# A change to a kernel

A Trainium2 kernel in Tile. Each change is traced through the code before it is run; then its result is given, and at the end why.

## The reference

~~~python
import numpy as np
def setup_inputs():
    batch, heads, seq, dim = (8, 12, 1024, 64)
    return {'Q': np.random.randn(batch, heads, seq, dim).astype(np.float32), 'K': np.random.randn(batch, heads, seq, dim).astype(np.float32), 'V': np.random.randn(batch, heads, seq, dim).astype(np.float32), 'stride': 64}
def reference(Q: np.ndarray, K: np.ndarray, V: np.ndarray, stride: int) -> np.ndarray:
    batch, heads, seq, dim = Q.shape
    scale = 1.0 / np.sqrt(dim)
    result = np.zeros_like(V)
    for i in range(seq):
        attend_positions = np.arange(0, seq, stride)
        q = Q[:, :, i:i + 1, :].copy()
        k = K[:, :, attend_positions, :].copy()
        v = V[:, :, attend_positions, :].copy()
        scores = np.einsum('bhqd,bhkd->bhqk', q, k) * scale
        weights = np.exp(scores - np.max(scores, axis=-1, keepdims=True))
        weights = weights / (np.sum(weights, axis=-1, keepdims=True) + 1e-10)
        result[:, :, i, :] = np.einsum('bhqk,bhkd->bhqd', weights, v)[:, :, 0, :]
    return result.astype(np.float32)
import numpy as _np_drawn
_drawn = setup_inputs
def setup_inputs():
    _np_drawn.random.seed(228257001)
    return _drawn()
~~~

## The kernel

This version passes the check below.

~~~python
import dataclasses
import math
from contextlib import ExitStack
import concourse.bass as bass
import concourse.tile as tile
from concourse import bass_utils, mybir
from concourse._compat import with_exitstack
FP32 = mybir.dt.float32
BF16 = mybir.dt.bfloat16
I16 = mybir.dt.int16
I32 = mybir.dt.int32
AF = mybir.ActivationFunctionType
ALU = mybir.AluOpType
def _ap_with(ap: bass.AP, new_ap, extra_offset: int = 0) -> bass.AP:
    return dataclasses.replace(
        ap, ap=[list(p) for p in new_ap], offset=ap.offset + extra_offset
    )
def _copy(nc, out: bass.AP, in_: bass.AP):
    sides = [
        mybir.BassSymbolicTensorAccessPattern(
            ap=side.ap, dtype=side.dtype, bass_ap=side,
            is_dma=True, for_custom_bir_dma=True,
        )
        for side in (in_, out)
    ]
    return nc.sync.add_instruction(
        mybir.InstDMACopy(
            name=nc.get_next_instruction_name(), engine=mybir.EngineType.SP,
            ins=sides[:1], outs=sides[1:], queue="qSPDynamicHW",
            mode="Copy",
        )
    )
class Program:
    ENGINES = ("PE", "DVE", "ACT", "POOL", "SP")
    def __init__(self, nc, tc):
        self.nc, self.tc, self.ops = nc, tc, []
        self.writer, self.readers = {}, {}
    def op(self, engine, fn, reads=(), writes=(), after=(), lane=None, gate=None, gates=(), looped=False, last=False):
        i = len(self.ops)
        deps, own = set(after), set()
        for k in reads:
            deps.add(self.writer.get(k))
            own.add(self.writer.get(k))
        for k in writes:
            deps.update(self.readers.get(k, ()))
            deps.add(self.writer.get(k))
            own.add(self.writer.get(k))
        deps.discard(None)
        for k in reads:
            self.readers.setdefault(k, []).append(i)
        for k in writes:
            self.writer[k], self.readers[k] = i, []
        self.ops.append(dict(
            engine=engine, fn=fn, lane=lane or engine, deps=deps, own=own,
            gate=gate, gates=gates, last=last, looped=looped or engine == "PE",
        ))
        return i
    def plan(self):
        known = {e: {} for e in self.ENGINES}
        before = {e: {} for e in self.ENGINES}
        signals = set()
        carriers = {}
        for i, o in enumerate(self.ops):
            if o["gate"]:
                carriers.setdefault(o["gate"], []).append(i)
        def learn(e, d):
            for k, v in self.ops[d]["done"].items():
                known[e][k] = max(known[e].get(k, -1), v)
        for i, o in enumerate(self.ops):
            e, waits, gate_waits = o["engine"], [], list(o["gates"])
            for gate, n in o["gates"]:
                assert carriers[gate][n - 1] < i, (i, gate, n)
                learn(e, carriers[gate][n - 1])
            for d in sorted(o["deps"], reverse=True):
                p = self.ops[d]
                if p["lane"] == e and (e == "PE" or d not in o["own"]):
                    continue
                if known[e].get(p["lane"], -1) >= d:
                    continue
                assert not o["looped"], ("needs more gates", i, e, d, p["lane"])
                while d is not None and self.ops[d]["gate"]:
                    later = (j for j in range(d + 1, i) if self.ops[j]["lane"] == p["lane"])
                    d = next(later, None)
                if d is None:
                    d = self.ops.index(p)
                    gate_waits.append((p["gate"], carriers[p["gate"]].index(d) + 1))
                else:
                    waits.append(d)
                learn(e, d)
            o["waits"], o["gates"] = waits, gate_waits
            signals.update(waits)
            done = dict(known[e])
            if o["lane"] == e:
                for k, v in before[e].items():
                    done[k] = max(done.get(k, -1), v)
                before[e] = done
            done[o["lane"]] = i
            o["done"] = done
        counts = {}
        for i, o in enumerate(self.ops):
            transfer = o["lane"] != o["engine"]
            o["step"] = 16 if transfer else int(i in signals or o["engine"] == "PE" or o["last"])
            if o["gate"]:
                assert not transfer and i not in signals, (i, o)
                o["step"] = 0
            assert o["step"] or o["gate"] or not o["looped"], (i, o)
            if o["step"]:
                counts[o["lane"]] = counts.get(o["lane"], 0) + o["step"]
            o["count"] = counts.get(o["lane"], 0)
        return counts, list(carriers)
    def emit(self, loops):
        nc = self.nc
        engines = {
            "PE": nc.tensor, "DVE": nc.vector, "ACT": nc.scalar,
            "POOL": nc.gpsimd, "SP": nc.sync,
        }
        counts, names = self.plan()
        sems = {lane: nc.alloc_semaphore(f"at_{lane}") for lane in counts}
        gates = {name: nc.alloc_semaphore(f"gate_{name}") for name in names}
        with self.tc.tile_critical(no_gpsimd_drain=True):
            for e in ("ACT", "DVE", "POOL"):
                engines[e].addr_align(128, max_nops=0)
            for o in self.ops:
                if o["looped"]:
                    continue
                for gate, n in o["gates"]:
                    engines[o["engine"]].wait_ge(gates[gate], n)
                for d in o["waits"]:
                    p = self.ops[d]
                    engines[o["engine"]].wait_ge(sems[p["lane"]], p["count"])
                r = o["fn"]()
                if o["gate"]:
                    r.then_inc(gates[o["gate"]], 1)
                elif o["step"]:
                    r.then_inc(sems[o["lane"]], o["step"])
            nc.sync.wait_ge(sems["POOL"], counts["POOL"])
            for loop in loops:
                loop(sems, gates)
        stores = [(sems[lane], n) for lane, n in counts.items() if lane.startswith("out")]
        return stores, [*sems.values(), *gates.values()]
@with_exitstack
def kernel_body(
    ctx: ExitStack,
    tc: tile.TileContext,
    Q: bass.AP,
    K: bass.AP,
    V: bass.AP,
    stride: int,
    out: bass.AP,
):
    nc = tc.nc
    B, H, S, D = Q.shape
    NK = S // stride
    scale = 1.0 / math.sqrt(D)
    P = 128
    HG = 4
    NG = B * H // HG
    NC = NG // 2
    SD = S * D
    KW = P + NK
    TURN = 4
    ROUNDS = 8
    assert B * H == NG * HG and S == 1024 and D == 64 and NK == 16 and NG % TURN == NG % ROUNDS == 0
    QBUFS = 10
    OBUFS = 8
    sb = ctx.enter_context(tc.tile_pool(name="sb", bufs=1))
    ps = ctx.enter_context(tc.tile_pool(name="ps", bufs=1, space=bass.MemoryType.PSUM))
    edge = sb.tile([P, 32], FP32, name="edge")
    k_raw = sb.tile([P, NC, D], FP32, name="k_raw")
    v_raw = sb.tile([P, NC, D], FP32, name="v_raw")
    k_bf = sb.tile([P, NC, D], BF16, name="k_bf")
    identity = sb.tile([P, P], BF16, name="identity")
    qn = [sb.tile([P, 32 * D], FP32, name=f"qn{i}") for i in range(QBUFS)]
    qb = [sb.tile([P, 32 * D], BF16, name=f"qb{i}") for i in range(2)]
    out_all = [sb.tile([P, 2, 4, 8, D], FP32, name=f"out_sb{i}") for i in range(OBUFS // 2)]
    out_sb = [out_all[i // 2][:, i % 2] for i in range(OBUFS)]
    qt = [sb.tile([P, 32 * D], BF16, name=f"qt{i}") for i in range(2)]
    rec = [sb.tile([P, 8, 4], FP32, name=f"rec{i}") for i in range(2)]
    w_all = sb.tile([P, 2, 8, P], BF16, name="w_all")
    v_all = sb.tile([P, 4, 4 * D + 4], BF16, name="v_all")
    w_bufs, v_bufs = [w_all[:, i] for i in range(2)], [v_all[:, i] for i in range(4)]
    k_t = sb.tile([P, NG + 1, 2, KW], BF16, name="k_t")
    k_r = sb.tile([P, NC, D], BF16, name="k_r")
    v_bf = sb.tile([P, NC, D], BF16, name="v_bf")
    v_rep = sb.tile([P, NC, 2, D], BF16, name="v_rep")
    perm_v = sb.tile([P, 2, 2, 2, 2, NK], BF16, name="perm_v")
    s_sel = sb.tile([P, 4], BF16, name="s_sel")
    mask = sb.tile([P, 4, D], BF16, name="mask")
    sc_ps = [ps.tile([P, 512], FP32, name=f"sc{i}") for i in range(2)]
    o_ps = [ps.tile([P, 3, 512], FP32, name=f"o{i}") for i in range(2)]
    prog = Program(nc, tc)
    op = prog.op
    stored = {}
    blocks = ((0, 3), (3, 2), (5, 3))
    def load(g):
        n = 32
        op("SP", lambda: _copy(
            nc, qn[g % QBUFS],
            _ap_with(Q, [[HG * SD // n, n], [1, HG * SD // n]], g * HG * SD),
        ), writes=[f"qn{g % QBUFS}{h}" for h in range(2)], lane=f"q{g % QBUFS}")
    kv_src = [[stride * D, P], [2 * HG * SD, NC], [1, D]]
    def load_rows(name, tile_, src, lane):
        op("SP", lambda: nc.sync.dma_start(tile_, _ap_with(src, kv_src)),
           writes=[name], lane=lane)
    load_rows("k_raw", k_raw, K, f"out{OBUFS - 2}")
    load(0)
    load_rows("v_raw", v_raw, V, f"out{OBUFS - 1}")
    for g in range(1, QBUFS):
        load(g)
    op("POOL", lambda: nc.gpsimd.memset(identity, 0.0), writes=["identity"])
    op("POOL", lambda: nc.gpsimd.affine_select(
        out=identity, in_=identity, compare_op=ALU.not_equal, fill=1.0, base=0,
        pattern=[[-1, P]], channel_multiplier=1,
    ), reads=["identity"], writes=["identity"])
    id_v = identity.rearrange("p (c b a k) -> p c b a k", c=2, b=2, a=2)
    for c in range(2):
        for a in range(2):
            op("POOL", lambda c=c, a=a: nc.gpsimd.tensor_copy(
                out=perm_v[:, c, a],
                in_=id_v[:, c, :, a].unsqueeze(2).to_broadcast([P, 2, 2, NK]),
            ), reads=["identity"], writes=[f"perm{c}{a}"])
    op("DVE", lambda: nc.vector.memset(k_t, 0.0),
       writes=[f"k_t{m}{c}{s}" for m in range(2) for c in range(2) for s in range(4)],
       gate="scaled")
    op("DVE", lambda: nc.vector.memset(w_all, 0.0),
       writes=[f"w{i}{a}" for i in range(2) for a in range(2)], gate="scaled")
    op("DVE", lambda: nc.vector.tensor_reduce(
        out=s_sel, in_=identity.rearrange("p (h s k) -> p s h k", h=2, s=4),
        op=ALU.max, axis=mybir.AxisListType.XY,
    ), reads=["identity"], writes=["s_sel"])
    op("POOL", lambda: nc.gpsimd.tensor_copy(
        out=v_all[:, :, 4 * D :], in_=s_sel.unsqueeze(1).to_broadcast([P, 4, 4])
    ), reads=["s_sel"], writes=["ones"])
    op("POOL", lambda: nc.gpsimd.tensor_copy(
        out=mask, in_=s_sel.unsqueeze(2).to_broadcast([P, 4, D])
    ), reads=["s_sel"], writes=["mask"])
    halves = (slice(0, 4), slice(4, NC))
    def key_rows(m):
        part = halves[m]
        op("ACT", lambda: nc.scalar.copy(k_bf[:, part], k_raw[:, part]),
           reads=["k_raw"], writes=[f"k_bf{m}"])
        op("DVE", lambda: nc.vector.transpose(
            k_r[:, part].rearrange("p n d -> p (n d)").bitcast(I32),
            k_bf[:, part].rearrange("p n d -> p (n d)").bitcast(I32),
        ), reads=[f"k_bf{m}"], writes=[f"k_r{m}"])
    def keys(m, c, s):
        part = halves[m]
        src, dst, col = 32 * (2 * c + s % 2), 32 * (2 * (s % 2) + s // 2), NK + 32 * s
        e, fn = (
            ("DVE", nc.vector.tensor_copy) if m else
            ("POOL", nc.gpsimd.tensor_copy) if s >= 2 else ("ACT", nc.scalar.copy)
        )
        op(e, lambda: fn(
            k_t[dst : dst + 32, 2 * part.start + c : 2 * part.stop : 2, :, col : col + NK],
            k_r[src : src + 32, part].rearrange(
                "p n (a k f) -> p a n f k", a=2, f=2
            )[:, s // 2],
        ), reads=[f"k_r{m}"] + ["mask", "turn"] * (e == "POOL"),
           writes=[f"k_t{m}{c}{s}"] + ["turn"] * (e == "POOL"), gate="copied" if (m, c, s) == (0, 1, 1) else None)
    def value_sums(n):
        rows = o_ps[n][:, 0:2, 0 : NC // 2 * D].rearrange("p c (n d) -> p c n d", d=D)
        for c in range(2):
            r = nc.tensor.matmul(
                rows[:, c], lhsT=perm_v[:, c].rearrange("p a b e k -> p (a b e k)"),
                rhs=v_bf[:, 6 * n : 6 * n + 6], start=True, stop=True,
            )
        return r
    def value_rows(n):
        op("PE", None, reads=["v_bf"] + [f"perm{c}{a}" for c in range(2) for a in range(2)],
           writes=[f"o{n}"], gates=[("masked", 1)], gate="out")
        rows = o_ps[n][:, 0:2, 0 : NC // 2 * D].rearrange("p c (n d) -> p c n d", d=D)
        op("DVE", lambda: nc.vector.tensor_copy(
            out=v_rep[:, 6 * n : 6 * n + 6].rearrange("p n c d -> p c n d"), in_=rows
        ), reads=[f"o{n}"], writes=[f"v_rep{n}"], gates=[("out", n + 1)])
    def values(g):
        v = v_bufs[g % 4]
        op("POOL", lambda: nc.gpsimd.tensor_tensor(
            out=v[:, 0 : 4 * D].rearrange("p (s d) -> p s d", s=4), in0=mask,
            in1=v_rep[:, g // 2, g % 2].unsqueeze(1).to_broadcast([P, 4, D]),
            op=ALU.mult,
        ), reads=["mask", "v_rep0", "v_rep1"], writes=[f"v{g % 4}"], gate="masked")
    half = 16 * D
    def cast(g):
        q, b = qn[g % QBUFS], qb[g % 2]
        op("ACT", lambda: nc.scalar.copy(b[:, half:], q[:, half:]),
           reads=[f"qn{g % QBUFS}1"], writes=[f"qb{g % 2}1"])
        op("POOL", lambda: nc.gpsimd.tensor_copy(out=b[:, 0:half], in_=q[:, 0:half]),
           reads=[f"qn{g % QBUFS}0"] + [f"qb{g % 2}1"] * (g >= 2) + ["turn"] * (g < 2),
           writes=[f"qb{g % 2}0"] + ["turn"] * (g < 2), gate="cast")
    def turn_over(g):
        return nc.vector.transpose(qt[g % 2].bitcast(I32), qb[g % 2].bitcast(I32))
    def transpose(g):
        k_in = {0: "00", 1: "01"}.get(g)
        op("DVE", lambda: turn_over(g),
           reads=[f"qb{g % 2}0", f"qb{g % 2}1"] + [f"k_t{k_in}{s}" for s in range(4) if k_in],
           writes=[f"qt{g % 2}"], gate="turned", gates=[("cast", g + 1)], looped=g >= 2)
    def scores(g):
        s = g % 2
        op("PE", None,
           reads=[f"qt{g % 2}"] + [f"k_t{int(min(g, NG - 1) >= 8)}{g % 2}{i}" for i in range(4)],
           writes=[f"sc{s}0", f"sc{s}1"], gates=[("turned", g + 1)])
        if g == NG:
            return
        sc, w = sc_ps[s], w_bufs[g % 2]
        for a in range(2):
            wa = w[64 * a : 64 * a + 64]
            op("ACT", lambda a=a, wa=wa: nc.scalar.activation(
                out=_ap_with(wa, [wa.ap[0], [P, 8], [1, 2], [2, 32]], extra_offset=64 * a),
                in_=sc[64 * a : 64 * a + 64].rearrange("p (t x q) -> p t x q", t=8, x=2),
                func=AF.Exp, bias=0.0, scale=scale,
            ), reads=[f"sc{s}{a}"], writes=[f"w{g % 2}{a}"], gate="raised" if a else None,
               after=[stored[g - OBUFS]] if a and g >= OBUFS else [])
    def parts(g, c):
        i0, n = blocks[c]
        r = rec[g % 2][:, i0 : i0 + n]
        o = o_ps[(3 * g + c) % 2][:, 0:n, 0 : 4 * D].rearrange("p i (s d) -> p i s d", s=4)
        to = out_sb[g % OBUFS][:, :, i0 : i0 + n].rearrange("p s i d -> p i s d")
        return r, o, to, r.unsqueeze(3).to_broadcast([P, n, 4, D])
    def outputs(g, c):
        t = (3 * g + c) % 2
        o_key, to_key = f"o{(3 * g + c) % 2}", f"out{g % OBUFS}{c}"
        op("PE", None, reads=[f"w{g % 2}0", f"w{g % 2}1", f"v{g % 4}", "ones"], writes=[o_key],
           gates=[
               [("raised", g + 1), ("masked", g + 2), ("scaled", 2 * g + 2)],
               [("copied", g + 1)], [("scaled", 2 * g + 3)],
           ][c], gate="out")
        r, o, to, by = parts(g, c)
        r_key = f"rec{g % 2}{c}"
        sums = op("DVE", None, reads=[o_key], writes=[r_key], gates=[("out", 3 * g + c + 3)],
                  gate="own" if c < 2 else None, looped=True)
        if c < 2:
            op("DVE", None, reads=[o_key, r_key], writes=[to_key], gate="scaled",
               gates=[("own", 2 * g + c + 1)], looped=True)
        else:
            op("ACT", lambda: nc.scalar.copy(to, o), reads=[o_key], writes=[to_key, f"copy{g}"],
               after=[sums])
            op("POOL", lambda: nc.gpsimd.tensor_tensor(out=to, in0=to, in1=by, op=ALU.mult),
               reads=[to_key, r_key], writes=[to_key], last=g == NG - 1)
    def send(g, n):
        o = out_sb[g % OBUFS]
        return _copy(
            nc,
            _ap_with(out, [[16 * D, P], [2 * SD, 2 * n], [1, 16 * D]], g * HG * SD),
            _ap_with(o, [o.ap[0], [1, 1], [1, 32 * n * D]]),
        )
    def store(g, n):
        both = range(g, g + n)
        sent = op("SP", lambda: send(g, n), lane=f"out{g % OBUFS}",
                  reads=[f"out{i % OBUFS}{c}" for i in both for c in range(3)])
        stored.update((i, sent) for i in both)
    key_rows(0)
    key_rows(1)
    for s in range(4):
        keys(0, 0, s)
    for s in range(4):
        keys(1, 0, s)
    cast(0)
    transpose(0)
    for s in range(4):
        keys(0, 1, s)
    for s in range(4):
        keys(1, 1, s)
    scores(0)
    cast(1)
    op("POOL", lambda: nc.gpsimd.tensor_copy(out=v_bf, in_=v_raw), reads=["v_raw"],
       writes=["v_bf"], gate="masked")
    value_rows(0)
    transpose(1)
    value_rows(1)
    values(0)
    values(1)
    cast(2)
    for g in range(NG):
        transpose(g + 2)
        if g + 3 < NG:
            cast(g + 3)
        elif g + 1 < NG:
            op("POOL", lambda: nc.gpsimd.nop(), reads=[f"out{(g - 1) % OBUFS}2"], gate="cast")
        if g + 2 < NG:
            values(g + 2)
        scores(g + 1)
        for c in range(3):
            outputs(g, c)
        if g + 1 < NG:
            op("ACT", lambda: nc.scalar.nop(), reads=[f"copy{g}"], gate="copied")
        if g + QBUFS < NG:
            load(g + QBUFS)
        if g < NG - QBUFS or g == NG - 2:
            store(g, 1)
        elif g % 2 and g < NG - 2:
            store(g - 1, 2)
    def dve_stream(sems, gates):
        dve = nc.vector
        with dve.Fori(0, NG // ROUNDS):
            for j in range(ROUNDS):
                dve.wait_ge(gates["cast"], j + 3)
                turn_over(j).then_inc(gates["turned"], 1)
                for c in range(3):
                    r, o, to, by = parts(j, c)
                    dve.wait_ge(gates["out"], 3 * j + c + 3)
                    sums = dve.reciprocal(r, o_ps[(3 * j + c) % 2][:, 0 : blocks[c][1], 4 * D : 4 * D + 4])
                    if c == 2:
                        sums.then_inc(sems["DVE"], 1)
                        continue
                    sums.then_inc(gates["own"], 1)
                    dve.wait_ge(gates["own"], 2 * j + c + 1)
                    dve.tensor_tensor(out=to, in0=o, in1=by, op=ALU.mult).then_inc(gates["scaled"], 1)
            for name, n in (("cast", 1), ("out", 3), ("own", 2)):
                dve.sem_inc(gates[name], -n * ROUNDS)
    def pe_stream(sems, gates):
        pe = nc.tensor
        def score_products(g, k):
            for e in range(2):
                for f in range(2):
                    r = pe.matmul(
                        sc_ps[g % 2], lhsT=k_t[:, k, f, NK * (1 - e) : NK * (1 - e) + P],
                        rhs=_ap_with(
                            qt[g % 2], [qt[g % 2].ap[0], [D, 8], [16 * D, 2], [2, 32]],
                            extra_offset=8 * D * e + f,
                        ),
                        start=e + f == 0, stop=e + f == 2,
                    )
            r.then_inc(sems["PE"], 1)
        pe.wait_ge(gates["turned"], 1)
        score_products(0, 0)
        pe.wait_ge(gates["masked"], 1)
        for n in range(2):
            value_sums(n).then_inc(gates["out"], 1)
        with pe.Fori(0, NG // TURN) as turn:
            for j in range(TURN):
                pe.wait_ge(gates["turned"], j + 2)
                score_products(j + 1, turn * TURN + (j + 1))
                for c, (i0, n) in enumerate(blocks):
                    if c == 0:
                        pe.wait_ge(gates["raised"], j + 1)
                        pe.wait_ge(gates["masked"], j + 2)
                    if c == 1:
                        pe.wait_ge(gates["copied"], j + 1)
                    else:
                        pe.wait_ge(gates["scaled"], 2 * j + 2 + c // 2)
                    for i in range(n):
                        r = pe.matmul(
                            o_ps[(3 * j + c) % 2][:, i, 0 : 4 * D + 4],
                            lhsT=w_bufs[j % 2][:, i0 + i], rhs=v_bufs[j % 4],
                            start=True, stop=True,
                        )
                    r.then_inc(gates["out"], 1)
            for name, n in (("turned", 1), ("raised", 1), ("masked", 1), ("scaled", 2), ("copied", 1)):
                pe.sem_inc(gates[name], -n * TURN)
    pending, sems = prog.emit([dve_stream, pe_stream])
    with tc.tile_critical(sync_engine=mybir.EngineType.Pool, no_gpsimd_drain=True) as landed:
        for sem, n in pending:
            nc.gpsimd.wait_ge(sem, n)
        nc.clear_and_free_semaphores(sems)
    tc.no_sync_barrier()
    end = send(NG - 1, 1)
    tc.declare_no_dep(end.ins, landed, reason="waits for the older stores alone")
_INS = ['Q', 'K', 'V', 'stride']
_OUTS = [((8, 12, 1024, 64), 'float32')]
_NUMBERS = {'stride': 64}
def kernel(**inputs):
    import numpy as _np
    import concourse.bacc as _bacc
    import concourse.tile as _tile
    from concourse import mybir as _mybir
    from concourse.bass_utils import run_bass_kernel_spmd as _run
    nc = _bacc.Bacc("TRN2", target_bir_lowering=False, num_devices=1)
    arrays, args = {}, []
    for name in _INS:
        if name in _NUMBERS:
            args.append(_NUMBERS[name])
            continue
        a = _np.ascontiguousarray(inputs[name])
        if a.dtype.kind in "iu":
            a = a.astype(_np.int64)
        arrays[f"in_{name}_dram"] = a
        args.append(nc.dram_tensor(f"in_{name}_dram", a.shape, _mybir.dt.from_np(a.dtype), kind="ExternalInput").ap())
    for i, (shape, dtype) in enumerate(_OUTS):
        dt = _mybir.dt.from_np(_np.dtype(dtype))
        args.append(nc.dram_tensor(f"out_{i}_dram", shape, dt, kind="ExternalOutput").ap())
    with _tile.TileContext(nc) as tc:
        kernel_body(tc, *args)
    r = _run(nc, [arrays], core_ids=[0])
    got = tuple(r.results[0][f"out_{i}_dram"] for i in range(len(_OUTS)))
    return got[0]
~~~

## The check

Each version is built for the chip and then run in the instruction-level simulator with its race detector on. The run must end, and the outputs must be finite and agree with the reference within bounds. A version can fail by a data race, a semaphore race, a deadlock, NaN or inf, wrong values, a read of memory that it has not written, or a refusal by the build. The simulator fills memory that was never written with NaN and refuses most reads of bytes that still belong to an earlier tile. Tile gives a tile its slot at its first write; tiles of one tag take their slots in the order in which the code first writes them, while other ready work may be reordered; a deadlock over slots is found when the kernel is built.

## Change 1, to the kernel above

~~~diff
--- before.py
+++ after.py
@@ -52,7 +52,7 @@
             self.writer[k], self.readers[k] = i, []
         self.ops.append(dict(
             engine=engine, fn=fn, lane=lane or engine, deps=deps, own=own,
-            gate=gate, gates=gates, last=last, looped=looped or engine == "PE",
+            gate=gate, gates=gates, last=last, looped=looped,
         ))
         return i
     def plan(self):
@@ -82,8 +82,7 @@
                     later = (j for j in range(d + 1, i) if self.ops[j]["lane"] == p["lane"])
                     d = next(later, None)
                 if d is None:
-                    d = self.ops.index(p)
-                    gate_waits.append((p["gate"], carriers[p["gate"]].index(d) + 1))
+                    raise AssertionError(("nothing behind the gate", i, e, p["gate"]))
                 else:
                     waits.append(d)
                 learn(e, d)
@@ -108,7 +107,7 @@
                 counts[o["lane"]] = counts.get(o["lane"], 0) + o["step"]
             o["count"] = counts.get(o["lane"], 0)
         return counts, list(carriers)
-    def emit(self, loops):
+    def emit(self, loop, taken):
         nc = self.nc
         engines = {
             "PE": nc.tensor, "DVE": nc.vector, "ACT": nc.scalar,
@@ -120,11 +119,16 @@
         with self.tc.tile_critical(no_gpsimd_drain=True):
             for e in ("ACT", "DVE", "POOL"):
                 engines[e].addr_align(128, max_nops=0)
+            begun = False
             for o in self.ops:
                 if o["looped"]:
+                    if not begun:
+                        loop(sems, gates)
+                        begun = True
                     continue
                 for gate, n in o["gates"]:
-                    engines[o["engine"]].wait_ge(gates[gate], n)
+                    assert o["engine"] == "PE"
+                    engines[o["engine"]].wait_ge(gates[gate], n - begun * taken.get(gate, 0))
                 for d in o["waits"]:
                     p = self.ops[d]
                     engines[o["engine"]].wait_ge(sems[p["lane"]], p["count"])
@@ -133,9 +137,7 @@
                     r.then_inc(gates[o["gate"]], 1)
                 elif o["step"]:
                     r.then_inc(sems[o["lane"]], o["step"])
-            nc.sync.wait_ge(sems["POOL"], counts["POOL"])
-            for loop in loops:
-                loop(sems, gates)
+            nc.sync.wait_ge(sems["ACT"], counts["ACT"])
         stores = [(sems[lane], n) for lane, n in counts.items() if lane.startswith("out")]
         return stores, [*sems.values(), *gates.values()]
 @with_exitstack
@@ -157,41 +159,44 @@
     NG = B * H // HG
     NC = NG // 2
     SD = S * D
-    KW = P + NK
-    TURN = 4
-    ROUNDS = 8
-    assert B * H == NG * HG and S == 1024 and D == 64 and NK == 16 and NG % TURN == NG % ROUNDS == 0
+    TURN = 2
+    assert B * H == NG * HG and S == 1024 and D == 64 and NK == 16 and NG % TURN == 0
     QBUFS = 10
     OBUFS = 8
     sb = ctx.enter_context(tc.tile_pool(name="sb", bufs=1))
     ps = ctx.enter_context(tc.tile_pool(name="ps", bufs=1, space=bass.MemoryType.PSUM))
     edge = sb.tile([P, 32], FP32, name="edge")
+    qn = [sb.tile([P, 32 * D], FP32, name=f"qn{i}") for i in range(QBUFS)]
+    out_all = [sb.tile([P, 2, 2, 16, D], FP32, name=f"out_sb{i}") for i in range(OBUFS // 2)]
+    out_sb = [out_all[i // 2][:, i % 2] for i in range(OBUFS)]
     k_raw = sb.tile([P, NC, D], FP32, name="k_raw")
     v_raw = sb.tile([P, NC, D], FP32, name="v_raw")
+    qb = [sb.tile([P, 32 * D], BF16, name=f"qb{i}") for i in range(2)]
+    qt = [sb.tile([P, 32 * D], BF16, name=f"qt{i}") for i in range(2)]
     k_bf = sb.tile([P, NC, D], BF16, name="k_bf")
-    identity = sb.tile([P, P], BF16, name="identity")
-    qn = [sb.tile([P, 32 * D], FP32, name=f"qn{i}") for i in range(QBUFS)]
-    qb = [sb.tile([P, 32 * D], BF16, name=f"qb{i}") for i in range(2)]
-    out_all = [sb.tile([P, 2, 4, 8, D], FP32, name=f"out_sb{i}") for i in range(OBUFS // 2)]
-    out_sb = [out_all[i // 2][:, i % 2] for i in range(OBUFS)]
-    qt = [sb.tile([P, 32 * D], BF16, name=f"qt{i}") for i in range(2)]
-    rec = [sb.tile([P, 8, 4], FP32, name=f"rec{i}") for i in range(2)]
-    w_all = sb.tile([P, 2, 8, P], BF16, name="w_all")
-    v_all = sb.tile([P, 4, 4 * D + 4], BF16, name="v_all")
-    w_bufs, v_bufs = [w_all[:, i] for i in range(2)], [v_all[:, i] for i in range(4)]
-    k_t = sb.tile([P, NG + 1, 2, KW], BF16, name="k_t")
     k_r = sb.tile([P, NC, D], BF16, name="k_r")
     v_bf = sb.tile([P, NC, D], BF16, name="v_bf")
     v_rep = sb.tile([P, NC, 2, D], BF16, name="v_rep")
+    identity = sb.tile([P, P], BF16, name="identity")
     perm_v = sb.tile([P, 2, 2, 2, 2, NK], BF16, name="perm_v")
     s_sel = sb.tile([P, 4], BF16, name="s_sel")
     mask = sb.tile([P, 4, D], BF16, name="mask")
+    k_t = sb.tile([P, NG, 2, 4 * NK], BF16, name="k_t")
+    v_all = sb.tile([P, NG, 4 * D], BF16, name="v_all")
+    top = [sb.tile([P, 32], FP32, name=f"top{i}") for i in range(2)]
+    low = sb.tile([P, 32, NK], FP32, name="low")
+    ex = [sb.tile([P, 32, NK], FP32, name=f"ex{i}") for i in range(2)]
+    total = [sb.tile([P, 32], FP32, name=f"total{i}") for i in range(2)]
+    rec = [sb.tile([P, 32], FP32, name=f"rec{i}") for i in range(2)]
+    wt = [sb.tile([P, 32, NK], BF16, name=f"wt{i}") for i in range(2)]
+    wb_all = sb.tile([P, 2, 8, P], BF16, name="wb_all")
+    wb = [wb_all[:, i] for i in range(2)]
     sc_ps = [ps.tile([P, 512], FP32, name=f"sc{i}") for i in range(2)]
-    o_ps = [ps.tile([P, 3, 512], FP32, name=f"o{i}") for i in range(2)]
+    tp_ps = ps.tile([P, 8, D], BF16, name="tp")
+    o_ps = ps.tile([P, 4, 512], FP32, name="o")
     prog = Program(nc, tc)
     op = prog.op
     stored = {}
-    blocks = ((0, 3), (3, 2), (5, 3))
     def load(g):
         n = 32
         op("SP", lambda: _copy(
@@ -207,6 +212,7 @@
     load_rows("v_raw", v_raw, V, f"out{OBUFS - 1}")
     for g in range(1, QBUFS):
         load(g)
+    op("ACT", lambda: nc.scalar.nop(), gate="freed")
     op("POOL", lambda: nc.gpsimd.memset(identity, 0.0), writes=["identity"])
     op("POOL", lambda: nc.gpsimd.affine_select(
         out=identity, in_=identity, compare_op=ALU.not_equal, fill=1.0, base=0,
@@ -217,23 +223,19 @@
         for a in range(2):
             op("POOL", lambda c=c, a=a: nc.gpsimd.tensor_copy(
                 out=perm_v[:, c, a],
-                in_=id_v[:, c, :, a].unsqueeze(2).to_broadcast([P, 2, 2, NK]),
+                in_=id_v[:, c, :, a].unsqueeze(1).to_broadcast([P, 2, 2, NK]),
             ), reads=["identity"], writes=[f"perm{c}{a}"])
     op("DVE", lambda: nc.vector.memset(k_t, 0.0),
-       writes=[f"k_t{m}{c}{s}" for m in range(2) for c in range(2) for s in range(4)],
-       gate="scaled")
-    op("DVE", lambda: nc.vector.memset(w_all, 0.0),
-       writes=[f"w{i}{a}" for i in range(2) for a in range(2)], gate="scaled")
+       writes=[f"k_t{m}{c}{s}" for m in range(2) for c in range(2) for s in range(4)])
     op("DVE", lambda: nc.vector.tensor_reduce(
         out=s_sel, in_=identity.rearrange("p (h s k) -> p s h k", h=2, s=4),
         op=ALU.max, axis=mybir.AxisListType.XY,
     ), reads=["identity"], writes=["s_sel"])
     op("POOL", lambda: nc.gpsimd.tensor_copy(
-        out=v_all[:, :, 4 * D :], in_=s_sel.unsqueeze(1).to_broadcast([P, 4, 4])
-    ), reads=["s_sel"], writes=["ones"])
-    op("POOL", lambda: nc.gpsimd.tensor_copy(
         out=mask, in_=s_sel.unsqueeze(2).to_broadcast([P, 4, D])
     ), reads=["s_sel"], writes=["mask"])
+    op("DVE", lambda: nc.vector.memset(wb_all, 0.0),
+       writes=[f"wb{i}{a}" for i in range(2) for a in range(2)])
     halves = (slice(0, 4), slice(4, NC))
     def key_rows(m):
         part = halves[m]
@@ -243,99 +245,138 @@
             k_r[:, part].rearrange("p n d -> p (n d)").bitcast(I32),
             k_bf[:, part].rearrange("p n d -> p (n d)").bitcast(I32),
         ), reads=[f"k_bf{m}"], writes=[f"k_r{m}"])
-    def keys(m, c, s):
+    def keys(m, c, h, engine):
         part = halves[m]
-        src, dst, col = 32 * (2 * c + s % 2), 32 * (2 * (s % 2) + s // 2), NK + 32 * s
-        e, fn = (
-            ("DVE", nc.vector.tensor_copy) if m else
-            ("POOL", nc.gpsimd.tensor_copy) if s >= 2 else ("ACT", nc.scalar.copy)
-        )
-        op(e, lambda: fn(
+        src, dst = 32 * (2 * c + h // 2), 32 * h
+        col = 32 * (h % 2) + NK * (h // 2)
+        fn = {
+            "DVE": nc.vector.tensor_copy, "POOL": nc.gpsimd.tensor_copy, "ACT": nc.scalar.copy,
+        }[engine]
+        op(engine, lambda: fn(
             k_t[dst : dst + 32, 2 * part.start + c : 2 * part.stop : 2, :, col : col + NK],
             k_r[src : src + 32, part].rearrange(
                 "p n (a k f) -> p a n f k", a=2, f=2
-            )[:, s // 2],
-        ), reads=[f"k_r{m}"] + ["mask", "turn"] * (e == "POOL"),
-           writes=[f"k_t{m}{c}{s}"] + ["turn"] * (e == "POOL"), gate="copied" if (m, c, s) == (0, 1, 1) else None)
-    def value_sums(n):
-        rows = o_ps[n][:, 0:2, 0 : NC // 2 * D].rearrange("p c (n d) -> p c n d", d=D)
-        for c in range(2):
-            r = nc.tensor.matmul(
-                rows[:, c], lhsT=perm_v[:, c].rearrange("p a b e k -> p (a b e k)"),
-                rhs=v_bf[:, 6 * n : 6 * n + 6], start=True, stop=True,
+            )[:, h % 2],
+        ), reads=[f"k_r{m}"], writes=[f"k_t{m}{c}{h}"])
+    def value_rows(n):
+        rows = o_ps[:, 2 * n : 2 * n + 2, 0 : NC // 2 * D].rearrange("p c (n d) -> p c n d", d=D)
+        def products():
+            for c in range(2):
+                r = nc.tensor.matmul(
+                    rows[:, c], lhsT=perm_v[:, c].rearrange("p a i b k -> p (a i b k)"),
+                    rhs=v_bf[:, 6 * n : 6 * n + 6], start=True, stop=True,
+                )
+            return r
+        op("PE", products, reads=["v_bf"] + [f"perm{c}{a}" for c in range(2) for a in range(2)],
+           writes=[f"o{n}"], gates=[("values", 1)])
+        op("DVE", lambda: nc.vector.tensor_copy(
+            out=v_rep[:, 6 * n : 6 * n + 6].rearrange("p n c d -> p c n d"), in_=rows
+        ), reads=[f"o{n}"], writes=[f"v_rep{n}"])
+    def values(n):
+        op("POOL", lambda: nc.gpsimd.tensor_tensor(
+            out=v_all[:, 2 * n : 2 * n + 2].rearrange("p c (s d) -> p c s d", s=4),
+            in0=mask.unsqueeze(1).to_broadcast([P, 2, 4, D]),
+            in1=v_rep[:, n].unsqueeze(2).to_broadcast([P, 2, 4, D]),
+            op=ALU.mult,
+        ), reads=["mask", f"v_rep{n // 6}"], writes=[f"v{n}"])
+    half = 16 * D
+    def cast(g, shared):
+        q, b = qn[g % QBUFS], qb[g % 2]
+        if shared:
+            op("ACT", lambda: nc.scalar.copy(b[:, half:], q[:, half:]),
+               reads=[f"qn{g % QBUFS}1"], writes=[f"qb{g % 2}1"])
+            op("POOL", lambda: nc.gpsimd.tensor_copy(out=b[:, 0:half], in_=q[:, 0:half]),
+               reads=[f"qn{g % QBUFS}0"], writes=[f"qb{g % 2}0"])
+        else:
+            op("POOL", lambda: nc.gpsimd.tensor_copy(out=b, in_=q),
+               reads=[f"qn{g % QBUFS}{h}" for h in range(2)],
+               writes=[f"qb{g % 2}{h}" for h in range(2)])
+    def transpose(g):
+        k_in = {0: "00", 1: "01", 8: "10", 9: "11"}.get(g)
+        words = qt[g % 2].bitcast(I32)
+        op("DVE", lambda: nc.vector.transpose(
+            _ap_with(words, [words.ap[0], [1, 2], [D, 16], [2, 32]]), qb[g % 2].bitcast(I32),
+        ), reads=[f"qb{g % 2}0", f"qb{g % 2}1"] + [f"k_t{k_in}{h}" for h in range(4) if k_in],
+           writes=[f"qt{g % 2}"], gate="turned")
+    def score_products(g, k):
+        for i in range(8):
+            for f in range(2):
+                r = nc.tensor.matmul(
+                    _ap_with(
+                        sc_ps[g % 2], [sc_ps[g % 2].ap[0], [64, 2], [1, 32]],
+                        extra_offset=128 * (i // 2) + 32 * (i % 2),
+                    ),
+                    lhsT=_ap_with(qt[g % 2], [qt[g % 2].ap[0], [2, P]], extra_offset=2 * P * i + f),
+                    rhs=k_t[:, k, f], start=f == 0, stop=f == 1,
+                )
+        return r
+    def scores(g, looped):
+        op("PE", None if looped else lambda: score_products(g, g),
+           reads=[f"qt{g % 2}"] + [f"k_t{int(g >= 8)}{g % 2}{h}" for h in range(4)],
+           writes=[f"sc{g % 2}"], gates=[("turned", g + 1)], looped=looped)
+    def largest(g):
+        s = sc_ps[g % 2].rearrange("p (t k) -> p t k", k=NK)
+        m = top[g % 2]
+        op("DVE", lambda: nc.vector.tensor_reduce(
+            out=m, in_=s, op=ALU.max, axis=mybir.AxisListType.X,
+        ), reads=[f"sc{g % 2}"], writes=[f"top{g % 2}"])
+        op("DVE", lambda: nc.vector.tensor_tensor(
+            out=low, in0=s, in1=m.unsqueeze(2).to_broadcast([P, 32, NK]), op=ALU.subtract,
+        ), reads=[f"sc{g % 2}", f"top{g % 2}"], writes=["low"])
+    def raise_(g):
+        op("ACT", lambda: nc.scalar.activation(
+            out=ex[g % 2], in_=low, func=AF.Exp, bias=0.0, scale=scale,
+        ), reads=["low"], writes=[f"ex{g % 2}"])
+    def sums(g):
+        t, r = total[g % 2], rec[g % 2]
+        op("DVE", lambda: nc.vector.tensor_reduce(
+            out=t, in_=ex[g % 2], op=ALU.add, axis=mybir.AxisListType.X,
+        ), reads=[f"ex{g % 2}"], writes=[f"total{g % 2}"])
+        op("DVE", lambda: nc.vector.reciprocal(r, t),
+           reads=[f"total{g % 2}"], writes=[f"rec{g % 2}"])
+    def weights(g):
+        op("POOL", lambda: nc.gpsimd.tensor_tensor(
+            out=wt[g % 2], in0=ex[g % 2],
+            in1=rec[g % 2].unsqueeze(2).to_broadcast([P, 32, NK]), op=ALU.mult,
+        ), reads=[f"ex{g % 2}", f"rec{g % 2}"], writes=[f"wt{g % 2}"], gate="weighted")
+    def turn_products(g):
+        for c in range(4):
+            r = nc.tensor.transpose(
+                tp_ps[:, 2 * c : 2 * c + 2].rearrange("p a b -> p (a b)"),
+                wt[g % 2][:, 8 * c : 8 * c + 8].rearrange("p t k -> p (t k)"), identity,
             )
         return r
-    def value_rows(n):
-        op("PE", None, reads=["v_bf"] + [f"perm{c}{a}" for c in range(2) for a in range(2)],
-           writes=[f"o{n}"], gates=[("masked", 1)], gate="out")
-        rows = o_ps[n][:, 0:2, 0 : NC // 2 * D].rearrange("p c (n d) -> p c n d", d=D)
-        op("DVE", lambda: nc.vector.tensor_copy(
-            out=v_rep[:, 6 * n : 6 * n + 6].rearrange("p n c d -> p c n d"), in_=rows
-        ), reads=[f"o{n}"], writes=[f"v_rep{n}"], gates=[("out", n + 1)])
-    def values(g):
-        v = v_bufs[g % 4]
-        op("POOL", lambda: nc.gpsimd.tensor_tensor(
-            out=v[:, 0 : 4 * D].rearrange("p (s d) -> p s d", s=4), in0=mask,
-            in1=v_rep[:, g // 2, g % 2].unsqueeze(1).to_broadcast([P, 4, D]),
-            op=ALU.mult,
-        ), reads=["mask", "v_rep0", "v_rep1"], writes=[f"v{g % 4}"], gate="masked")
-    half = 16 * D
-    def cast(g):
-        q, b = qn[g % QBUFS], qb[g % 2]
-        op("ACT", lambda: nc.scalar.copy(b[:, half:], q[:, half:]),
-           reads=[f"qn{g % QBUFS}1"], writes=[f"qb{g % 2}1"])
-        op("POOL", lambda: nc.gpsimd.tensor_copy(out=b[:, 0:half], in_=q[:, 0:half]),
-           reads=[f"qn{g % QBUFS}0"] + [f"qb{g % 2}1"] * (g >= 2) + ["turn"] * (g < 2),
-           writes=[f"qb{g % 2}0"] + ["turn"] * (g < 2), gate="cast")
-    def turn_over(g):
-        return nc.vector.transpose(qt[g % 2].bitcast(I32), qb[g % 2].bitcast(I32))
-    def transpose(g):
-        k_in = {0: "00", 1: "01"}.get(g)
-        op("DVE", lambda: turn_over(g),
-           reads=[f"qb{g % 2}0", f"qb{g % 2}1"] + [f"k_t{k_in}{s}" for s in range(4) if k_in],
-           writes=[f"qt{g % 2}"], gate="turned", gates=[("cast", g + 1)], looped=g >= 2)
-    def scores(g):
-        s = g % 2
-        op("PE", None,
-           reads=[f"qt{g % 2}"] + [f"k_t{int(min(g, NG - 1) >= 8)}{g % 2}{i}" for i in range(4)],
-           writes=[f"sc{s}0", f"sc{s}1"], gates=[("turned", g + 1)])
-        if g == NG:
-            return
-        sc, w = sc_ps[s], w_bufs[g % 2]
+    def turn(g, looped):
+        op("PE", None if looped else lambda: turn_products(g),
+           reads=[f"wt{g % 2}", "identity"], writes=["tp0", "tp1"], gates=[("weighted", g + 1)], looped=looped)
+    def spread(g):
         for a in range(2):
-            wa = w[64 * a : 64 * a + 64]
-            op("ACT", lambda a=a, wa=wa: nc.scalar.activation(
-                out=_ap_with(wa, [wa.ap[0], [P, 8], [1, 2], [2, 32]], extra_offset=64 * a),
-                in_=sc[64 * a : 64 * a + 64].rearrange("p (t x q) -> p t x q", t=8, x=2),
-                func=AF.Exp, bias=0.0, scale=scale,
-            ), reads=[f"sc{s}{a}"], writes=[f"w{g % 2}{a}"], gate="raised" if a else None,
-               after=[stored[g - OBUFS]] if a and g >= OBUFS else [])
-    def parts(g, c):
-        i0, n = blocks[c]
-        r = rec[g % 2][:, i0 : i0 + n]
-        o = o_ps[(3 * g + c) % 2][:, 0:n, 0 : 4 * D].rearrange("p i (s d) -> p i s d", s=4)
-        to = out_sb[g % OBUFS][:, :, i0 : i0 + n].rearrange("p s i d -> p i s d")
-        return r, o, to, r.unsqueeze(3).to_broadcast([P, n, 4, D])
-    def outputs(g, c):
-        t = (3 * g + c) % 2
-        o_key, to_key = f"o{(3 * g + c) % 2}", f"out{g % OBUFS}{c}"
-        op("PE", None, reads=[f"w{g % 2}0", f"w{g % 2}1", f"v{g % 4}", "ones"], writes=[o_key],
-           gates=[
-               [("raised", g + 1), ("masked", g + 2), ("scaled", 2 * g + 2)],
-               [("copied", g + 1)], [("scaled", 2 * g + 3)],
-           ][c], gate="out")
-        r, o, to, by = parts(g, c)
-        r_key = f"rec{g % 2}{c}"
-        sums = op("DVE", None, reads=[o_key], writes=[r_key], gates=[("out", 3 * g + c + 3)],
-                  gate="own" if c < 2 else None, looped=True)
-        if c < 2:
-            op("DVE", None, reads=[o_key, r_key], writes=[to_key], gate="scaled",
-               gates=[("own", 2 * g + c + 1)], looped=True)
-        else:
-            op("ACT", lambda: nc.scalar.copy(to, o), reads=[o_key], writes=[to_key, f"copy{g}"],
-               after=[sums])
-            op("POOL", lambda: nc.gpsimd.tensor_tensor(out=to, in0=to, in1=by, op=ALU.mult),
-               reads=[to_key, r_key], writes=[to_key], last=g == NG - 1)
+            rows = slice(64 * a, 64 * a + 64)
+            op("ACT", lambda rows=rows: nc.scalar.copy(wb[g % 2][rows, :, rows], tp_ps[rows]),
+               reads=[f"tp{a}"], writes=[f"wb{g % 2}{a}"], gate="copied" if a else None)
+    def output_products(g, k, n):
+        for c in range(2 * n, 2 * n + 2):
+            for u in range(2):
+                r = nc.tensor.matmul(
+                    _ap_with(
+                        o_ps, [o_ps.ap[0], [128, 2], [256, 2], [1, D]],
+                        extra_offset=512 * c + D * u,
+                    ),
+                    lhsT=wb[g % 2][:, 2 * c + u], rhs=v_all[:, k], start=True, stop=True,
+                )
+        return r
+    def outputs(g, n, looped):
+        op("PE", None if looped else lambda: output_products(g, g, n),
+           reads=[f"wb{g % 2}0", f"wb{g % 2}1", f"v{g // 2}"], writes=[f"o{n}"],
+           gates=[[("copied", g + 1)], [("freed", g + 1)]][n], looped=looped)
+    def evict(g, n):
+        to = out_sb[g % OBUFS].rearrange("p b (c x) d -> p c b (x d)", c=4)[:, 2 * n : 2 * n + 2]
+        op("ACT", lambda: nc.scalar.copy(
+            to, o_ps[:, 2 * n : 2 * n + 2].rearrange("p c (b x) -> p c b x", b=2),
+        ), reads=[f"o{n}"], writes=[f"out{g % OBUFS}{n}"],
+           after=[stored[g - OBUFS]] if g >= OBUFS else [], last=g == NG - 1 and n == 1)
+        if n and g + 1 < NG:
+            op("ACT", lambda: nc.scalar.nop(), reads=[f"out{g % OBUFS}{n}"], gate="freed")
     def send(g, n):
         o = out_sb[g % OBUFS]
         return _copy(
@@ -346,108 +387,79 @@
     def store(g, n):
         both = range(g, g + n)
         sent = op("SP", lambda: send(g, n), lane=f"out{g % OBUFS}",
-                  reads=[f"out{i % OBUFS}{c}" for i in both for c in range(3)])
+                  reads=[f"out{i % OBUFS}{c}" for i in both for c in range(2)])
         stored.update((i, sent) for i in both)
     key_rows(0)
     key_rows(1)
-    for s in range(4):
-        keys(0, 0, s)
-    for s in range(4):
-        keys(1, 0, s)
-    cast(0)
+    for h in range(4):
+        keys(0, 0, h, "DVE" if h >= 2 else "ACT")
+    cast(0, True)
     transpose(0)
-    for s in range(4):
-        keys(0, 1, s)
-    for s in range(4):
-        keys(1, 1, s)
-    scores(0)
-    cast(1)
+    for h in range(4):
+        keys(0, 1, h, "DVE" if h >= 2 else "ACT")
+    scores(0, False)
+    cast(1, True)
+    transpose(1)
+    scores(1, False)
     op("POOL", lambda: nc.gpsimd.tensor_copy(out=v_bf, in_=v_raw), reads=["v_raw"],
-       writes=["v_bf"], gate="masked")
+       writes=["v_bf"], gate="values")
     value_rows(0)
-    transpose(1)
     value_rows(1)
+    cast(2, True)
     values(0)
-    values(1)
-    cast(2)
+    looped_groups = NG - TURN
     for g in range(NG):
-        transpose(g + 2)
+        looped = g < looped_groups
+        largest(g)
+        raise_(g)
+        if g + 2 < NG:
+            transpose(g + 2)
+        sums(g)
         if g + 3 < NG:
-            cast(g + 3)
-        elif g + 1 < NG:
-            op("POOL", lambda: nc.gpsimd.nop(), reads=[f"out{(g - 1) % OBUFS}2"], gate="cast")
+            cast(g + 3, False)
+        if 1 <= g <= 4:
+            for h in range(2):
+                keys(1, (g - 1) // 2, 2 * ((g - 1) % 2) + h, "DVE" if h else "ACT")
+        weights(g)
+        if g % 2 == 0 and g // 2 + 1 < NC:
+            values(g // 2 + 1)
         if g + 2 < NG:
-            values(g + 2)
-        scores(g + 1)
-        for c in range(3):
-            outputs(g, c)
-        if g + 1 < NG:
-            op("ACT", lambda: nc.scalar.nop(), reads=[f"copy{g}"], gate="copied")
-        if g + QBUFS < NG:
-            load(g + QBUFS)
-        if g < NG - QBUFS or g == NG - 2:
-            store(g, 1)
-        elif g % 2 and g < NG - 2:
-            store(g - 1, 2)
-    def dve_stream(sems, gates):
-        dve = nc.vector
-        with dve.Fori(0, NG // ROUNDS):
-            for j in range(ROUNDS):
-                dve.wait_ge(gates["cast"], j + 3)
-                turn_over(j).then_inc(gates["turned"], 1)
-                for c in range(3):
-                    r, o, to, by = parts(j, c)
-                    dve.wait_ge(gates["out"], 3 * j + c + 3)
-                    sums = dve.reciprocal(r, o_ps[(3 * j + c) % 2][:, 0 : blocks[c][1], 4 * D : 4 * D + 4])
-                    if c == 2:
-                        sums.then_inc(sems["DVE"], 1)
-                        continue
-                    sums.then_inc(gates["own"], 1)
-                    dve.wait_ge(gates["own"], 2 * j + c + 1)
-                    dve.tensor_tensor(out=to, in0=o, in1=by, op=ALU.mult).then_inc(gates["scaled"], 1)
-            for name, n in (("cast", 1), ("out", 3), ("own", 2)):
-                dve.sem_inc(gates[name], -n * ROUNDS)
+            scores(g + 2, looped)
+        if g >= 1:
+            evict(g - 1, 0)
+        turn(g, looped)
+        spread(g)
+        if g >= 1:
+            evict(g - 1, 1)
+            if g - 1 + QBUFS < NG:
+                load(g - 1 + QBUFS)
+            if g - 1 < NG - QBUFS:
+                store(g - 1, 1)
+            elif (g - 1) % 2 and g - 1 < NG - 2:
+                store(g - 2, 2)
+            elif g - 1 == NG - 2:
+                store(g - 1, 1)
+        outputs(g, 0, looped)
+        outputs(g, 1, looped)
+    evict(NG - 1, 0)
+    evict(NG - 1, 1)
     def pe_stream(sems, gates):
         pe = nc.tensor
-        def score_products(g, k):
-            for e in range(2):
-                for f in range(2):
-                    r = pe.matmul(
-                        sc_ps[g % 2], lhsT=k_t[:, k, f, NK * (1 - e) : NK * (1 - e) + P],
-                        rhs=_ap_with(
-                            qt[g % 2], [qt[g % 2].ap[0], [D, 8], [16 * D, 2], [2, 32]],
-                            extra_offset=8 * D * e + f,
-                        ),
-                        start=e + f == 0, stop=e + f == 2,
-                    )
-            r.then_inc(sems["PE"], 1)
-        pe.wait_ge(gates["turned"], 1)
-        score_products(0, 0)
-        pe.wait_ge(gates["masked"], 1)
-        for n in range(2):
-            value_sums(n).then_inc(gates["out"], 1)
-        with pe.Fori(0, NG // TURN) as turn:
+        done = sems["PE"]
+        with pe.Fori(0, looped_groups // TURN) as turn_:
             for j in range(TURN):
-                pe.wait_ge(gates["turned"], j + 2)
-                score_products(j + 1, turn * TURN + (j + 1))
-                for c, (i0, n) in enumerate(blocks):
-                    if c == 0:
-                        pe.wait_ge(gates["raised"], j + 1)
-                        pe.wait_ge(gates["masked"], j + 2)
-                    if c == 1:
-                        pe.wait_ge(gates["copied"], j + 1)
-                    else:
-                        pe.wait_ge(gates["scaled"], 2 * j + 2 + c // 2)
-                    for i in range(n):
-                        r = pe.matmul(
-                            o_ps[(3 * j + c) % 2][:, i, 0 : 4 * D + 4],
-                            lhsT=w_bufs[j % 2][:, i0 + i], rhs=v_bufs[j % 4],
-                            start=True, stop=True,
-                        )
-                    r.then_inc(gates["out"], 1)
-            for name, n in (("turned", 1), ("raised", 1), ("masked", 1), ("scaled", 2), ("copied", 1)):
-                pe.sem_inc(gates[name], -n * TURN)
-    pending, sems = prog.emit([dve_stream, pe_stream])
+                pe.wait_ge(gates["turned"], j + 3)
+                score_products(j, turn_ * TURN + (j + 2)).then_inc(done, 1)
+                pe.wait_ge(gates["weighted"], j + 1)
+                turn_products(j).then_inc(done, 1)
+                pe.wait_ge(gates["copied"], j + 1)
+                output_products(j, turn_ * TURN + j, 0).then_inc(done, 1)
+                pe.wait_ge(gates["freed"], j + 1)
+                output_products(j, turn_ * TURN + j, 1).then_inc(done, 1)
+            for name in ("turned", "weighted", "copied", "freed"):
+                pe.sem_inc(gates[name], -TURN)
+    taken = dict.fromkeys(("turned", "weighted", "copied", "freed"), looped_groups)
+    pending, sems = prog.emit(pe_stream, taken)
     with tc.tile_critical(sync_engine=mybir.EngineType.Pool, no_gpsimd_drain=True) as landed:
         for sem, n in pending:
             nc.gpsimd.wait_ge(sem, n)
~~~

### Trace

1. The diff, in order.
- `Program.op`: `looped` no longer forced for PE. `plan`: an assertion replaces the fallback gate wait. `emit`: one loop, emitted at the first looped op; `begun * taken` rebases later PE waits; SP ends on the ACT count.
- Tiles: `TURN = 2`; new `top`, `low`, `ex`, `total`, `wt`, `wb_all`, `tp_ps`; `o_ps` is one 4-bank tile; `k_t` has 64 columns; `v_all` holds 24 groups.
- An ACT nop opens gate `freed`. `perm_v` uses `unsqueeze(1)`. The ones columns go.
- `keys`, `value_rows`, `values`, `cast`, `transpose` are rewritten.
- Scores put queries on partitions; softmax subtracts the maximum; `turn`, `spread`, `outputs`, `evict` follow.
- Main loop reordered; `dve_stream` gone; `pe_stream` rewritten.

2. Space. Bytes per partition: edge 128, `qn` 81920, `out_all` 65536, raws 6144, `qb`+`qt` 16384, `k_bf`+`k_r`+`v_bf` 4608, `v_rep` 3072, identity 256, `perm_v` 512, `s_sel` 32 when padded, mask 512, `k_t` 24·2·64·2 = 6144, `v_all` 12288, `top` 256, `low` 2048, `ex` 4096, `total`+`rec` 512, `wt` 2048, `wb_all` 4096. The sum is 210592. The Trainium skill's page "SBUF — State Buffer" leaves about 208 KiB, so about 2,200 bytes remain. PSUM: 2 + 1 + 4 = 7 banks of 8.

3. Does the query layout agree with the scores? Q partition p is head p//32, rows r = 0..31. The transpose writes row r = 16b+t, lane j at word 64t+2j+b; the last is 960+62+1 = 1023, in range. `lhsT` for i takes words 128i+m, so t = 2i+m//64, j = (m%64)//2, b = m%2. Keys of head h sit on rows 32h, columns 32(h%2)+16(h//2). The output AP sends them to tile 8(i//2)+4(h%2)+2(i%2)+h//2. For i = 7, h = 3 that is tile 31, columns 496..511. Each f pair closes before the next i, so `start=f == 0` destroys no open sum.

4. Do the keys match? K partition is 64c+16h+k. After 32-blocks it is block 2c+h//2, half h%2; `src` and `[:, h % 2]` say the same. The slice 8+c:24:2 has 8 groups, like `part`. They agree.

5. Does V meet the same head? Tile 8c+4a+s holds head 2(s%2)+a. `perm_v` column (a,i,b,k) selects source 64c+32b+16a+k, head 2b+a, at row 64a+32i+16b+k, hence s = 2i+b. That is the same head, so the changed `unsqueeze(1)` is required here. The mask selects (p//16)%4 = s.

6. Are the weights turned and returned correctly? Transpose c gives rows (t,k), columns 64u+x. `spread` puts [64a rows, 2c+u, 64a+x]; the other blocks stay zero from the memset. The product lands at 512c+64u+128(s//2)+256(s%2). Query position is 32(x//2)+16(x%2)+4c+2(s//2)+u = 16x+4c+2(s//2)+u. `evict` gives half s%2, row 4c+2(s//2)+u; `send` gives partition 64a+x head a, position 16x, and two heads further per half. This is exact. The largest end is 64+128+256+64 = 512, inside one bank.

7. Operands. The PE transpose has bf16 in and bf16 out, which the PSUM page requires; 128 columns, even and aligned. DVE subtract has one PSUM input. GpSimd touches SBUF alone. The transpose's output has three free dimensions against one flat input of 1024; the Trainium skill does not say that counts must be shaped alike. Nothing printed forbids it.

8. Gate values. Before the loop PE waits `turned` 1 and 2. Trip 0 waits 3 and 4, then subtracts 2; 11 trips subtract 22 of 24. Score groups run 2..23. Trip 5 uses groups 10, 11 and score groups 12, 13; trip 10 uses 20, 21 and 22, 23. After it, `weighted` 23-22 = 1, `copied` 1, `freed` 1, then 2 for each. `freed` has 1+23 = 24 carriers, enough for `outputs(23,1)`. Only PE waits on these gates. PE completions are four per group in both stream and plan, in the same order.

9. Can a looped PE op lack knowledge? `scores(g+2)` overwrites `sc`; `transpose(g+2)` follows both readers in `largest(g)` on DVE. `turn(g)` overwrites `tp`; `outputs(g-1,0)` had waited for `spread(g-1)`. `outputs(g,0)` overwrites `o0`; `evict(g-1,0)` precedes `spread(g)` on ACT. `outputs(g,1)` waits for the nop that waits for `evict(g-1,1)`. For g = 0 the value readers on DVE precede `rec(0)`, which `weights(0)` waited for. `scores(8)` needs late keys; `transpose(8)` reads `k_t10*`, finished at g = 2, and `transpose(9)` reads `k_t11*`, finished at g = 4. `values(n)` comes before `weights(2n)` on Pool.

10. Does the new assertion fire? `cast(2)` depends on gated `transpose(0)`; ungated DVE key copies follow it. `cast(3)` after `transpose(1)` finds the `v_rep` copies. `raise_(22)` against `weights(20)` is known through `spread(21)`. `spread(g+2)` against gated `spread(g)` is known through PE. v_bf is consumed after gate `values`. It does not fire at these places.

11. Buffer reuse on the other engines. `low` is rewritten after `sums(g)` waited for `raise_(g)`. `wt` at g follows `turn(g-2)`, known through `rec(g)`, `raise_(g)`, `spread(g-1)`. `wb` at g waits for `turn(g)`, which follows `outputs(g-2,1)` on PE. `evict(8)` waits for store 0, and `evict(22)` for the pair 14, 15, recorded at g = 16. Stores: 0..13 single, pairs 14 to 21, 22 single, 23 last. The last `evict` carries `last`, and SP waits for it before the final send.

12. Does a cycle exist? ACT: `raise_(g)`, `evict(g-1,0)`, `spread(g)`, `evict(g-1,1)`, `freed`. PE: `scores(g+2)`, `turn(g)`, `outputs(g,0)`, `outputs(g,1)`. `outputs(g,1)` needs only ACT work already queued behind PE's earlier `turn(g)`. Pool's `cast(g+3)` needs `transpose(g+1)` and a load issued six trips earlier for late groups. No cycle closes.

13. Weighing. No fault was found. The riskiest new access is the rewrite of banks 2 and 3 by `outputs(g,1)`, closed by the `freed` nop reading `out…1`. Left over are the strided transpose form and a PE loop placed between other engines' instructions, both resting on unseen builder behaviour. The forecast is a pass.

Verdict before the run: it passes the check (chance of passing: 83 in 100).

### Result

The version passed the check. It also gave the right result on a Trainium2 chip.

## Why change 1 passed

A near version failed with a data race:

~~~text
RaceCondition: Serialization hazard (Pool instruction with Q7 core 2 reading SBUF partitions 32-47 then Pool instruction with Q7 core 0 reading SBUF partitions 32-47): the earlier instruction is Pool instruction #12 and engine Pool is only synchronized with Pool instructions through #7 when the current instruction issues; two Q7 cores both reading, or both writing, the same 16 SBUF partitions at the same time can corrupt data and hang the Pool engine (seen on trn2 hardware). Make the Pool engine wait for the earlier instruction's completion before it issues the current one.
Earlier instruction:
[cut]
~~~

From that version to this one:

~~~diff
--- before.py
+++ after.py
@@ -393,9 +393,9 @@
     key_rows(1)
     for h in range(4):
-        keys(0, 0, h, "POOL" if h >= 2 else "ACT")
+        keys(0, 0, h, "DVE" if h >= 2 else "ACT")
     cast(0, True)
     transpose(0)
     for h in range(4):
-        keys(0, 1, h, "POOL" if h >= 2 else "ACT")
+        keys(0, 1, h, "DVE" if h >= 2 else "ACT")
     scores(0, False)
     cast(1, True)
@@ -420,5 +420,5 @@
         if 1 <= g <= 4:
             for h in range(2):
-                keys(1, (g - 1) // 2, 2 * ((g - 1) % 2) + h, "POOL")
+                keys(1, (g - 1) // 2, 2 * ((g - 1) % 2) + h, "DVE" if h else "ACT")
         weights(g)
         if g % 2 == 0 and g // 2 + 1 < NC:
~~~

The easiest place to break is GpSimd's core-to-partition split. `plan` skips a same-engine dependency unless it is in `own`, and read-after-read is never in it. The near version ran `keys(0, 0, h, "POOL")` for h = 2 and 3, with `src` = 32 and `dst` = 64 or 96. Core 0 then reads partitions 32-47, which core 2 reads in an instruction starting at partition 0. The message names exactly this pair of cores, with Pool synchronized only through #7 and #12 outstanding. It does not name the operations; the earlier one is likely the `mask` copy, the later one likely the h = 2 key copy, which waits for `k_r0` from DVE and for nothing on Pool.

The rule that two cores must not read, or write, the same 16 partitions at once comes from the message. The starting kernel also had Pool key copies at shifted starts; `["mask", "turn"] * (e == "POOL")` made them wait there, and this change drops it. Here `"DVE" if h >= 2 else "ACT"` and `"DVE" if h else "ACT"` take all key copies off Pool. Every remaining Pool compute operand (identity, `perm_v`, `mask`, `v_bf`, casts, `values`, `weights`) starts at partition 0, so each core keeps its own partitions. Dependent Pool results still get waits through `own`. Of the near version's other Pool key copies, `keys(0, 1, h, "POOL")` and all but the first inside the group loop also had shifted starts and no serializing keys; the printed message reports only the one pair.

The trace in hindsight. The forecast was right. Recounting gives 210592 bytes with about 2,200 left, 7 banks, 11 trips leaving `turned` at 2, and 24 `freed` carriers. Steps 3 to 6 close the layout, steps 8 to 12 the ordering and reuse. The gap is in step 7: "GpSimd touches SBUF alone" checks the memory but not the start partitions of Pool operands, so the risk shown by the near version was never closed. Step 13 named the rewrite of banks 2 and 3 instead. Steps 7 and 13 left the strided transpose form and the placement of the PE loop to unseen builder behaviour; the build and the correct chip run settle both for this program.

To carry over. When a partition-shifting copy moves onto or off GpSimd, or its serializing keys are removed, compare the start partitions of neighbouring Pool operands, reads against reads and writes against writes included.
